# Output columns of the first retention half run as joint pairs, with head 4's query/key projection interleaved into the first pair and head 4 given its own step order

A Trainium2 kernel in Tile, reviewed for correctness before it was run.

## The reference

~~~python
import jax, jax.numpy as jnp
from jax import lax
import numpy as np
D_MODEL = 2048
BATCH = 1
SEQ = 256
DEPTH = 2
EXPAND = 2
D_INNER = EXPAND * D_MODEL
N_MIXERS = 2
N_GLA = (DEPTH + 1) // 2
N_RET = DEPTH // 2
EPS = 1e-6
GLA_HEADS = 4
GLA_DK = D_MODEL // 2
GLA_HEAD_K = GLA_DK // GLA_HEADS
GLA_HEAD_V = D_INNER // GLA_HEADS
GLA_GATE_RANK = 16
GLA_GATE_TEMP = 16.0
GLA_CHUNK = 64
RET_HEADS = 8
RET_DK = D_MODEL
RET_HEAD_K = RET_DK // RET_HEADS
RET_HEAD_V = D_INNER // RET_HEADS
RET_CHUNK = 64
ROPE_BASE = 10000.0
kernel_name = "hybrid_gla_retnet_trunk"
def rms_norm(x, g):
    xf = x.astype(jnp.float32)
    xn = xf * lax.rsqrt(jnp.mean(xf * xf, axis=-1, keepdims=True) + EPS)
    return xn.astype(x.dtype) * g
def to_chunks(t, c):
    b, s, h, d = t.shape
    return t.reshape(b, s // c, c, h, d).transpose(1, 0, 3, 2, 4)
def from_chunks(t):
    nc, b, h, c, d = t.shape
    return t.transpose(1, 0, 3, 2, 4).reshape(b, nc * c, h, d)
def gla_mixer(h, w_in, w_a1, w_a2, b_a, head_g, w_out):
    B, S, _ = h.shape
    proj = h @ w_in
    q, k, v, gate = jnp.split(proj, [GLA_DK, 2 * GLA_DK, 2 * GLA_DK + D_INNER], axis=-1)
    log_a = jax.nn.log_sigmoid(((h @ w_a1) @ w_a2 + b_a).astype(jnp.float32)) / GLA_GATE_TEMP
    hd = lambda t, d: t.reshape(B, S, GLA_HEADS, d).astype(jnp.float32)
    qc = to_chunks(hd(q, GLA_HEAD_K) * (GLA_HEAD_K ** -0.5), GLA_CHUNK)
    kc = to_chunks(hd(k, GLA_HEAD_K), GLA_CHUNK)
    vc = to_chunks(hd(v, GLA_HEAD_V), GLA_CHUNK)
    ac = to_chunks(hd(log_a, GLA_HEAD_K), GLA_CHUNK)
    causal = jnp.tril(jnp.ones((GLA_CHUNK, GLA_CHUNK), dtype=bool))[:, :, None]
    def step(state, inp):
        qb, kb, vb, ab = inp
        cum = jnp.cumsum(ab, axis=-2)
        last = cum[..., -1:, :]
        inter = jnp.einsum('bhtk,bhkv->bhtv', qb * jnp.exp(cum), state)
        diff = cum[:, :, :, None, :] - cum[:, :, None, :, :]
        decay = jnp.where(causal, jnp.exp(jnp.where(causal, diff, 0.0)), 0.0)
        scores = jnp.einsum('bhtk,bhsk,bhtsk->bhts', qb, kb, decay)
        intra = jnp.einsum('bhts,bhsv->bhtv', scores, vb)
        new_state = jnp.exp(last)[:, :, 0, :, None] * state + jnp.einsum(
            'bhsk,bhsv->bhkv', kb * jnp.exp(last - cum), vb)
        return new_state, inter + intra
    s0 = jnp.zeros((B, GLA_HEADS, GLA_HEAD_K, GLA_HEAD_V), jnp.float32)
    _, o = lax.scan(step, s0, (qc, kc, vc, ac))
    o = from_chunks(o)
    o = o * lax.rsqrt(jnp.mean(o * o, axis=-1, keepdims=True) + EPS)
    o = o.reshape(B, S, D_INNER).astype(h.dtype) * head_g
    return (o * jax.nn.silu(gate)) @ w_out
def apply_rotary(t, cos, sin):
    t1, t2 = jnp.split(t, 2, axis=-1)
    return jnp.concatenate([t1 * cos - t2 * sin, t2 * cos + t1 * sin], axis=-1)
def retention_mixer(h, positions, w_in, gn_g, gn_b, w_out):
    B, S, _ = h.shape
    proj = h @ w_in
    q, k, v, gate = jnp.split(proj, [RET_DK, 2 * RET_DK, 2 * RET_DK + D_INNER], axis=-1)
    q = q.reshape(B, S, RET_HEADS, RET_HEAD_K).astype(jnp.float32)
    k = k.reshape(B, S, RET_HEADS, RET_HEAD_K).astype(jnp.float32) * (RET_HEAD_K ** -0.5)
    v = v.reshape(B, S, RET_HEADS, RET_HEAD_V).astype(jnp.float32)
    inv_freq = ROPE_BASE ** (-jnp.arange(RET_HEAD_K // 2, dtype=jnp.float32) / (RET_HEAD_K // 2))
    ang = positions.astype(jnp.float32)[..., None] * inv_freq
    cos, sin = jnp.cos(ang)[:, :, None, :], jnp.sin(ang)[:, :, None, :]
    q, k = apply_rotary(q, cos, sin), apply_rotary(k, cos, sin)
    log_gamma = jnp.log1p(-jnp.exp2(-5.0 - jnp.arange(RET_HEADS, dtype=jnp.float32)))
    idx = jnp.arange(RET_CHUNK, dtype=jnp.float32)
    dpos = idx[:, None] - idx[None, :]
    dmat = jnp.where(dpos >= 0, jnp.exp(log_gamma[:, None, None] * jnp.where(dpos >= 0, dpos, 0.0)), 0.0)
    xi = jnp.exp(log_gamma[:, None] * (idx + 1.0))[..., None]
    zeta = jnp.exp(log_gamma[:, None] * (RET_CHUNK - 1.0 - idx))[..., None]
    g_chunk = jnp.exp(log_gamma * RET_CHUNK)[:, None, None]
    def step(state, inp):
        qb, kb, vb = inp
        scores = jnp.einsum('bhtk,bhsk->bhts', qb, kb) * dmat
        intra = jnp.einsum('bhts,bhsv->bhtv', scores, vb)
        inter = jnp.einsum('bhtk,bhkv->bhtv', qb, state) * xi
        new_state = g_chunk * state + jnp.einsum('bhsk,bhsv->bhkv', kb * zeta, vb)
        return new_state, intra + inter
    s0 = jnp.zeros((B, RET_HEADS, RET_HEAD_K, RET_HEAD_V), jnp.float32)
    _, o = lax.scan(step, s0, (to_chunks(q, RET_CHUNK), to_chunks(k, RET_CHUNK), to_chunks(v, RET_CHUNK)))
    o = from_chunks(o)
    mu = jnp.mean(o, axis=-1, keepdims=True)
    var = jnp.mean(jnp.square(o - mu), axis=-1, keepdims=True)
    o = ((o - mu) * lax.rsqrt(var + EPS)).reshape(B, S, D_INNER).astype(h.dtype)
    o = o * gn_g + gn_b
    return (o * jax.nn.silu(gate)) @ w_out
def setup_inputs(seed: int = 0) -> dict:
    key = jax.random.key(seed)
    ks = jax.random.split(key, 16)
    nrm = lambda k, shape, fan_in: jax.random.normal(k, shape, jnp.float32) * fan_in ** -0.5
    x = jax.random.normal(ks[0], (BATCH, SEQ, D_MODEL), jnp.float32)
    offsets = jax.random.randint(ks[1], (BATCH, 1), 0, 1024, dtype=jnp.int32)
    positions = offsets + jnp.arange(SEQ, dtype=jnp.int32)[None, :]
    gla_in = 2 * GLA_DK + 2 * D_INNER
    ret_in = 2 * RET_DK + 2 * D_INNER
    return {
        "x": x,
        "positions": positions,
        "gla_norm": 1.0 + 0.02 * jax.random.normal(ks[2], (N_GLA, D_MODEL), jnp.float32),
        "gla_w_in": nrm(ks[3], (N_GLA, D_MODEL, gla_in), D_MODEL),
        "gla_w_a1": nrm(ks[4], (N_GLA, D_MODEL, GLA_GATE_RANK), D_MODEL),
        "gla_w_a2": nrm(ks[5], (N_GLA, GLA_GATE_RANK, GLA_DK), GLA_GATE_RANK),
        "gla_b_a": 0.1 * jax.random.normal(ks[6], (N_GLA, GLA_DK), jnp.float32),
        "gla_head_g": 1.0 + 0.02 * jax.random.normal(ks[7], (N_GLA, D_INNER), jnp.float32),
        "gla_w_out": nrm(ks[8], (N_GLA, D_INNER, D_MODEL), D_INNER),
        "ret_norm": 1.0 + 0.02 * jax.random.normal(ks[9], (N_RET, D_MODEL), jnp.float32),
        "ret_w_in": nrm(ks[10], (N_RET, D_MODEL, ret_in), D_MODEL),
        "ret_gn_g": 1.0 + 0.02 * jax.random.normal(ks[11], (N_RET, D_INNER), jnp.float32),
        "ret_gn_b": 0.02 * jax.random.normal(ks[12], (N_RET, D_INNER), jnp.float32),
        "ret_w_out": nrm(ks[13], (N_RET, D_INNER, D_MODEL), D_INNER),
        "final_norm": 1.0 + 0.02 * jax.random.normal(ks[14], (D_MODEL,), jnp.float32),
    }
def reference(x, positions, gla_norm, gla_w_in, gla_w_a1, gla_w_a2, gla_b_a, gla_head_g, gla_w_out,
              ret_norm, ret_w_in, ret_gn_g, ret_gn_b, ret_w_out, final_norm):
    h = x
    for i in range(DEPTH):
        j = i // N_MIXERS
        if i % N_MIXERS == 0:
            h = h + gla_mixer(rms_norm(h, gla_norm[j]), gla_w_in[j], gla_w_a1[j], gla_w_a2[j],
                              gla_b_a[j], gla_head_g[j], gla_w_out[j])
        else:
            h = h + retention_mixer(rms_norm(h, ret_norm[j]), positions, ret_w_in[j],
                                    ret_gn_g[j], ret_gn_b[j], ret_w_out[j])
    return rms_norm(h, final_norm)
_drawn_inputs = setup_inputs
def setup_inputs(seed=0):
    import zlib
    import numpy as np
    out = dict(_drawn_inputs(seed))
    spreads = {}
    factors = {'gla_head_g': 4.294,
     'ret_norm': 2.983,
     'ret_gn_g': 6.26,
     'ret_gn_b': 6.318,
     'final_norm': 2.78}
    for name, (base, spread) in spreads.items():
        noise = np.random.default_rng([zlib.crc32(name.encode()), seed]).standard_normal(out[name].shape)
        drawn = base * np.exp(spread * noise) if base else spread * noise
        out[name] = __import__('jax').numpy.asarray(drawn.astype(out[name].dtype))
    for name, factor in factors.items():
        out[name] = (out[name] * factor).astype(out[name].dtype)
    return out
~~~

## The kernel before

This version passed the check below.

Parts that the change does not touch are left out, as marked.

~~~python
from collections import deque
from contextlib import ExitStack
import numpy as np
import concourse.bass as bass
import concourse.tile as tile
from concourse import mybir
from concourse._compat import with_exitstack
F32 = mybir.dt.float32
F32R = mybir.dt.float32r
BF16 = mybir.dt.bfloat16
I32 = mybir.dt.int32
AF = mybir.ActivationFunctionType
ALU = mybir.AluOpType
P = 128
SEQ = 256
D = 2048
EPS = 1e-6
NKT = D // P
GW = 512
SUB = 2
NSUB = NKT // SUB
QK = 4
LOOK = 3
DMA_LOOK = 6
NRAW = 8
GLA_H, RET_H, HK = 4, 8, 256
LEVELS = [1, 2, 4, 8, 16, 32, 64]
SCALE = 1.0 / 16.0
TWO_PI = 2.0 * np.pi
# ... lines 30 to 39 left out
MAGIC = 1.5 * 2.0**23
PI_F32 = float(np.nextafter(np.float32(np.pi), np.float32(0)))
S_GN, S_HG, S_RN, S_BA, S_IF = 0, 16, 48, 64, 72
S_N = 73
S_HEAD = 16
WARM = 10
SPARE = {"lc": ("ao", "rqk", "rv", "rg", "ro"), "qk": ("ao", "ro")}
def _spare(load):
    return [NRAW + n for n, kinds in enumerate(SPARE.values()) if load[0][0] in kinds]
def _plan():
# ... lines 50 to 53 left out
    def use(c, pre=None, post=()):
        subs.append((c, pre, post))
    def plain(gid, js=range(NSUB)):
        for j in js:
            use(load(gid, j))
    def pair(g, v, q=None, order=None):
        order = (order or UNIT).split()
        x = [load(g, 0), load(g, 1)] if order[0] == "P1" else []
        z = []
        later = max(("P3", "P6"), key=order.index)
        for n, tok in enumerate(order):
            kind, i = tok[0], tok[1:]
            if kind in "qvg":
                plain({"q": q, "v": v, "g": g}[kind], [int(i)])
            elif tok == "z":
                z += [load(v, 2), load(v, 3)]
            elif tok == "P2":
                plain(g, [2, 3])
            else:
                if tok == "P1" and not x:
                    x += [load(g, 0), load(g, 1)]
                for j in range(2):
                    post = []
                    if tok == later:
                        post.append((z[j], (v, j)))
                    if tok == "P1":
                        post.append((x[j], (v, j)))
                    if tok == "P6":
                        post.append((x[j], (g, 2 + j)))
                    use(z[j] if tok in ("P3", "P7") else x[j], z[j] if tok == "P6" else None, post)
    def out_cols_of(name, half, cut, joint):
        for c in (0, 2):
            cols = [(name, half, c + n) for n in range(2)]
            if joint[c // 2]:
                pair(cols[1], cols[0])
                continue
            late = [range(NSUB)] if c or not cut else [range(cut), range(cut, NSUB)]
            for js in late:
                for x in cols:
                    plain(x, js)
    for half in range(2):
        for h in (2 * half, 2 * half + 1):
            plain(("aqk", h))
            for g in (2 * h, 2 * h + 1):
                if g in JOINT["a"]:
                    pair(("ag", g), ("av", g))
                else:
                    plain(("av", g))
                    plain(("ag", g))
        out_cols_of("ao", half, 0, JOINT["ao", half])
    for half in range(2):
        for h in range(4 * half, 4 * half + 4):
            pair(("rg", h), ("rv", h), ("rqk", h), ret_order(h))
        if half == 0:
            out_cols_of("ro", half, CUT, JOINT["ro", half])
    col = [("ro", 1, c) for c in range(4)]
    plain(col[0], range(CUT))
    plain(col[3], range(HEAD))
    plain(col[0], range(CUT, NSUB))
    pair(col[2], col[1])
    plain(col[3], range(HEAD, NSUB))
    places = {k: n for n, k in enumerate(loads)}
    for _, _, post in subs:
        for _, k in post:
            places.setdefault(k, len(places))
    last = {}
    for i, (c, pre, post) in enumerate(subs):
        last[c] = i
        if pre is not None:
            last[pre] = max(last.get(pre, i), i)
    free = [-1 - n for n in range(NRAW)] + [-1] * len(SPARE)
    buf = []
    for c in range(len(loads)):
        b = min([*range(NRAW), *_spare(loads[c])], key=lambda n: free[n])
        buf.append(b)
        free[b] = last[c]
    return loads, subs, places, last, buf
UNIT = "P1 v4 z P3 v5 P5 v6 P6 P2 v7 P7 g4 g5 P8 g6 g7"
MIXED = "q0 q1 P1 q2 q3 q4 z P5 q5 P6 q6 q7 P2 P3 v4 v5 v6 P7 v7 g4 g5 P8 g6 g7"
WHOLE = " ".join(f"q{j}" for j in range(NSUB)) + " " + UNIT
def ret_order(h):
    return MIXED if h % 4 else WHOLE
CUT = 6
HEAD = 4
EARLY = 2
JOINT = {
    "a": (5, 7),
    ("ao", 0): (True, True),
    ("ao", 1): (False, True),
    ("ro", 0): (False, True),
    ("ro", 1): (False, False),
}
@with_exitstack
def kernel_body(
    ctx: ExitStack,
    tc: tile.TileContext,
    w_all: bass.AP,
    x_head: bass.AP,
    x_t: bass.AP,
    x_n: bass.AP,
# ... lines 154 to 164 left out
):
    nc = tc.nc
    pool = lambda name, bufs, **kw: ctx.enter_context(tc.tile_pool(name=name, bufs=bufs, **kw))
# ... lines 168 to 174 left out
    sg_p = pool("sg", 2)
    t4_p = pool("t4", 4)
    sc_p = pool("sc", 1)
    gn_p = pool("gn", 3)
    st_p = pool("st", 4)
    psum = bass.MemoryType.PSUM
    acc_p = pool("acc", 1, space=psum)
    lev_p = pool("lev", 2, space=psum)
    mis_p = pool("mis", 2, space=psum)
    dram_p = pool("dram", 1, space=bass.MemoryType.DRAM)
    mm = nc.tensor.matmul
    keep = tc.keep_in_program_order
    def const(shape, name, dtype=F32):
        return one.tile(shape, dtype, tag=name, name=name)
# ... lines 189 to 192 left out
    added = set()
    slots = deque(range(4))
    cur = {}
    last0 = len(subs) - (NSUB - HEAD)
    def acc(n, name, shape=(P, GW), which=None):
        out = []
        for i in range(n):
            k = slots[0] if which is None else which[i]
            if which is None:
                slots.rotate(-1)
            out.append(acc_p.tile(list(shape), F32, tag=f"acc{k}", name=f"{name}{i}"))
        return out
    def block(key):
        return w_all[places[key]].rearrange("p (k n) -> p k n", n=GW)
    def emit_raw(parts=1):
        c = emitted["raw"]
        if bufs[c] < NRAW:
            t = raw_p.tile([P, SUB, GW], F32, tag=f"raw{bufs[c]}", name=f"raw{c}")
        else:
            t = t4_p.tile([P, SUB, GW], F32, tag=list(SPARE)[bufs[c] - NRAW], name=f"raw{c}", bufs=1)
# ... lines 213 to 231 left out
    def split_tiles(i):
        if i < last0:
            hi = hi_p.tile([P, SUB, GW], F32R, tag="hi", name=f"hi{i}")
            lo = lo_p.tile([P, SUB, GW], F32R, tag="lo", name=f"lo{i}")
# ... lines 236 to 238 left out
        return hi, t4_p.tile([P, SUB, GW], F32R, tag="t4", name=f"tail{j}")
# ... lines 240 to 280 left out
    def next_weights():
# ... lines 282 to 285 left out
        return splits.pop(i)
    def mm3(ps, lhs, kt, t, hi, lo, q, begin=0, end=NKT):
        xh = lhs[:, kt, 0, t * P : (t + 1) * P]
        xl = lhs[:, kt, 1, t * P : (t + 1) * P]
# ... lines 290 to 292 left out
        pin(mm(ps, xl, hi[:, q, :], start=False, stop=kt == end - 1))
    def group_x(lhs, name, hook=None, deadline=None):
        ps = acc(2, f"{name}_ps")
        steps_x(ps, lhs, range(NSUB), hook, deadline)
        return ps
    def steps_x(ps, lhs, js, hook=None, deadline=None, end=NSUB):
        for j in js:
            if j == deadline:
# ... lines 301 to 307 left out
            advance()
    def step_w(rhs, ps, j, given=True, early=False):
        hi, lo = next_weights()
        last = j == NSUB - 1
# ... lines 312 to 341 left out
    def evac_w(ps, dst, name):
        tmp = t4_p.tile([P, 4, SEQ], F32, tag="t4", name=f"{name}_h2")
# ... lines 344 to 350 left out
    def three(ps, xh, xl, hi, lo, q, stop):
# ... lines 352 to 357 left out
        if stop:
            closed.add(id(ps))
    def product(ps, left, stop=False):
        for j in range(2):
            hi, lo = next_weights()
            for q in range(SUB):
                k = j * SUB + q
                three(ps, left(k, 0), left(k, 1), hi, lo, q, stop and k == QK - 1)
    def direct(lhs, ps, j, stop=False):
        hi, lo = next_weights()
        for t in range(2):
# ... lines 369 to 372 left out
    def sums_in_rs(name):
        s = rs_p.tile([P, 4, QK, 2, P], F32R, tag="rs", name=name)
        cur["s_whole"] = s
        return lambda n: s[:, 2 * n : 2 * n + 2]
    def sums_in_v(name):
        return lambda n: v_p.tile([P, 2, QK, 2, P], F32R, tag="v", name=f"{name}{n}")
    def make_sums(lhs, name, where):
# ... lines 380 to 382 left out
        y = [t4_p.tile([P, QK, SEQ], F32, tag="t4", name=f"{name}_y{i}") for i in range(2)]
# ... lines 384 to 388 left out
        f = [t4_p.tile([P, 2, QK, P], F32, tag="t4", name=f"{name}_f{i}") for i in range(2)]
# ... lines 390 to 404 left out
    def keep_sums(name):
        kept = dram_p.tile([P, 4 * QK * 2 * P], F32R, tag=name, name=f"{name}_kept")
        keep(nc.gpsimd.dma_start(kept, cur["s_whole"].rearrange("p i k a t -> p (i k a t)")))
        cur["kept"] = kept
    def reload_sums(name):
        room = sums_in_rs(name)
        cur["s"] = [room(i // 2)[:, i % 2] for i in range(4)]
        s = cur["s_whole"]
        nc.gpsimd.dma_start(s.rearrange("p i k a t -> p (i k a t)"), cur["kept"])
    def get_resid(name):
        r = rs_p.tile([P, 2, D], F32, tag="rs", name=name)
        nc.gpsimd.dma_start(r, cur["resid_at"])
        cur["resid"] = r
    def put_resid(name):
        at = dram_p.tile([P, 2, D], F32, tag=name, name=name)
        nc.scalar.dma_start(at, cur["resid"])
        cur["resid_at"] = at
    def rsqrt(y, m, n, name):
        s = st_p.tile([P, 4, n], F32, tag="nw", name=f"{name}_nw")
# ... lines 424 to 426 left out
        for it in range(3):
            nc.vector.scalar_tensor_tensor(a, b, -0.5, m, ALU.mult, ALU.mult)
            nc.vector.tensor_tensor(a, a, b, ALU.mult)
            nc.vector.scalar_tensor_tensor(y if it == 2 else b, a, 1.5, b, ALU.add, ALU.mult)
    def split_scaled(dst, src, scale):
        nc.scalar.activation(dst[:, 0], src, AF.Copy, scale=scale)
        nc.vector.scalar_tensor_tensor(
# ... lines 434 to 437 left out
    cur["resid"] = rs_p.tile([P, 2, D], F32, tag="rs", name="resid")
# ... lines 439 to 445 left out
    mask_t = gn_p.tile([P, 8, P], BF16, tag="gn", name="mask")
    pat = const([P, 512], "pat", BF16)
    warm = sg_p.tile([P, 2, GW], F32, tag="sg", name="warm")[:, 0, 0:P]
    nc.gpsimd.memset(warm, 0.0)
    warm_ps = mis_p.tile([P, GW], F32, tag="mis", name="warm_ps")
# ... lines 451 to 458 left out
    def load_xt(c):
        t = t4_p.tile([P, 4, SEQ], F32, tag="t4", name=f"xt{c}")
# ... lines 461 to 478 left out
    head = v_p.tile([P, 4 * GW], F32, tag="v", name="head")[:, 0 : S_HEAD + 4 * SEQ]
# ... lines 480 to 493 left out
    wa1_src = t4_p.tile([P, NKT, 16], F32, tag="qk", name="wa1_src", bufs=1)
# ... lines 495 to 499 left out
    wa1 = t4_p.tile([P, NKT, 48], F32R, tag="lc", name="wa1", bufs=1)
# ... lines 501 to 508 left out
    def token_norm(r, name, ts=slice(0, 2)):
        n = ts.stop - ts.start
        m = st_p.tile([P, n], F32, tag="m", name=f"{name}_m")
        ss = st_p.tile([P, n], F32, tag="ss", name=f"{name}_ss")
# ... lines 513 to 515 left out
    def square_sum(t, c):
        junk = sg_p.tile([P, GW], F32, tag="sg", name="sqj")
# ... lines 518 to 520 left out
    zs = sc_p.tile([80, SEQ], F32R, tag="dm", name="zs", bufs=1)
    nc.gpsimd.memset(zs.bitcast(F32), 0.0)
    zps = mis_p.tile([48, 2, SEQ], F32, tag="mis", name="zps")
    def first_group(j):
# ... lines 525 to 538 left out
        if j == 6:
            keep(nc.sync.dma_start(ident, ident_in))
            wr = t4_p.tile([80, 2, GW], F32, tag="t4", name="wa2_src")
# ... lines 542 to 546 left out
            for hh in range(2):
                t = gn_p.tile([80, GW], F32R, tag="gn", name=f"wa2_{hh}")
# ... lines 549 to 559 left out
    def gate_low_rank():
# ... lines 561 to 570 left out
        za = t4_p.tile([16, 4, SEQ], F32, tag="t4", name="za")
# ... lines 572 to 575 left out
        dg = t4_p.tile([P, 2, P], F32, tag="t4", name="dg")
# ... lines 577 to 579 left out
        rb = mis_p.tile([16, SEQ], F32, tag="mis", name="rb")
# ... lines 581 to 588 left out
    def v_evac(ps, r2, name):
        v = v_p.tile([P, 2, 2, GW], F32R, tag="v", name=name)
# ... lines 591 to 596 left out
    def g_evac(ps, r, name):
        sg = sg_p.tile([P, 2, GW], F32, tag="sg", name=name)
# ... lines 599 to 611 left out
    def transpose_out(src, kt0, scale0, dst, name):
        for half in range(2):
            tp = mis_p.tile([P, 2, SEQ], F32, tag="mis", name=f"{name}_tp{half}")
# ... lines 615 to 634 left out
    def gla_decay(h, box):
        lc = t4_p.tile([P, 2, 512], F32, tag="lc", name=f"lc{h}", bufs=1)
        tot = st_p.tile([P, 4, 2], F32, tag="tot", name=f"tot{h}")
        yp = mis_p.tile([P, 2, SEQ], F32, tag="mis", name=f"y{h}")
# ... lines 639 to 642 left out
        t = t4_p.tile([P, 2, 512], F32, tag="t4", name=f"ya{h}")
# ... lines 644 to 659 left out
    def gla_scores(h, box):
# ... lines 661 to 663 left out
        ps = [lev_p.tile([P, 4, P], F32, tag="lev", name=f"lv{h}_{t}") for t in range(2)]
        diag = mis_p.tile([P, 2, P], F32, tag="mis", name=f"dg{h}")
        s32 = sc_p.tile([P, 3, P], F32, tag="s32", name=f"s32_{h}", bufs=1)
# ... lines 667 to 671 left out
        qkp = t4_p.tile([P, 2, 512], F32R, tag="t4", name=f"qkp{h}")
        qk32 = t4_p.tile([P, 512], F32, tag="t4", name=f"qk32_{h}")
# ... lines 674 to 676 left out
        def diag_mm():
            for kt in range(2):
                for part in range(2):
                    src = qkp[:, part].rearrange("p (z k t) -> p z k t", z=2, k=2)[:, :, kt, :]
                    mm(diag, ones_r, src, start=kt + part == 0, stop=kt + part == 2)
        def at(a, start, *dims):
            return bass.AP(a.tensor, a.offset + start, [a.ap[0], *[list(d) for d in dims]])
        todo = [diag_mm]
        for li, B in enumerate(LEVELS):
            n = P // B
            w = t4_p.tile([P, 2, 512], F32, tag="t4", name=f"w{h}_{li}")
# ... lines 688 to 694 left out
            else:
                end = st_p.tile([P, 2, 1], F32, tag="ref", name=f"ref{h}")
# ... lines 697 to 709 left out
        w = t4_p.tile([P, 2, 512], F32, tag="t4", name=f"w{h}_x")
# ... lines 711 to 720 left out
        sc = sc_p.tile([P, 2, 384], F32R, tag="sc", name=f"sc{h}")
        m = t4_p.tile([P, 8, P], F32, tag="t4", name=f"m{h}")
# ... lines 723 to 737 left out
    def gla_head(h):
# ... lines 739 to 742 left out
        if h > 0:
            banks = acc(2, f"gqk{h}_ps", (P, 2, SEQ))
            banks += [lev_p.tile([P, 2, SEQ], F32, tag="lev", name=f"gqk{h}_ps{c}") for c in (2, 3)]
# ... lines 746 to 749 left out
        qk = t4_p.tile([P, 2, 2 * SEQ], F32, tag="qk", name=f"qk{h}", bufs=1)
# ... lines 751 to 762 left out
        sso = st_p.tile([P, 2, 2], F32, tag="sso", name=f"sso{h}")
        def o_part(gi):
# ... lines 765 to 767 left out
            po = [mis_p.tile([P, GW], F32, tag="mis", name=f"go{g}_ps{t}") for t in range(2)]
            o_mms(hw["sc"], vs[gi], po)
            o = o_p.tile([P, 2, GW], F32, tag="o", name=f"go{g}")
# ... lines 771 to 777 left out
        def og_part(gj):
            g = 2 * h + gj
            if gj == 0:
                yield
                m = st_p.tile([P, 2], F32, tag="m", name=f"hm{h}")
                hr = st_p.tile([P, 2], F32, tag="hr", name=f"hr{h}")
# ... lines 784 to 796 left out
            yield from transpose_out(
                lambda t, j: o[:, t, j * P : (j + 1) * P],
                (g % 4) * 4,
                S_HG + 4 * g,
                ogt,
                f"got{g}",
            )
        def joint_turn(tok):
            if tok == "v4":
                o_part(0)
            elif tok == "g5":
                o_part(1)
            else:
                advance()
        for gi in range(2):
            g = 2 * h + gi
            if g in JOINT["a"]:
                v = v_p.tile([P, 2, 2, GW], F32R, tag="v", name=f"gv{g}")
                sg = sg_p.tile([P, 2, GW], F32, tag="sg", name=f"gsg{g}")
                o = o_p.tile([P, 2, GW], F32, tag="o", name=f"ge{g}")
                vs.append(v)
                sgs.append(sg)
                banks = [slots[n] for n in (1, 0, 2, 3)]
                slots.rotate(-2)
                values_and_gates(
                    xhl, UNIT, acc(4, f"ge{g}_ps", which=banks), lambda: v, lambda: sg, lambda: o, r, r2, joint_turn
                )
                continue
            def v_hook(j):
                if h > 0 and gi == 1 and j == 1:
                    o_part(0)
                if h == 1 and gi == 1 and j > 1:
                    if j == 2:
                        cur["making"] = make_sums(ogt, "osum", sums_in_v)
                    if j < 6:
                        next(cur["making"])
            def g_hook(j):
                if h == 0 and gi == 1 and j == 5:
# ... lines 835 to 837 left out
                if gi == 1 and h == 1 and j == 3:
                    next(cur["making"])
            if h == 0 and gi == 1:
                drain_side()
                side.append(scores())
            if h == 2 and gi == 0:
                side.append(make_sums(xhl, "xsum", sums_in_rs))
            pv = group_x(xhl, f"gv{g}", v_hook)
            vs.append(v_evac(pv, r2, f"gv{g}"))
            sgs.append(g_evac(group_x(xhl, f"gg{g}", g_hook), r, f"gsg{g}"))
        if 2 * h + 1 not in JOINT["a"]:
            drain_side()
        side.append(og_part(1))
    def out_cols(c, ps, t, first, final):
        dst = cur["resid"][:, t, c * GW : (c + 1) * GW]
        nc.vector.tensor_tensor(dst, ps, dst, ALU.add)
        if not first:
            square_sum(t, c)
        if final:
            nc.vector.tensor_tensor(dst, dst, fns[c], ALU.mult)
    fns = {}
    def out_transposes(c):
        return transpose_out(
            lambda t, j: cur["resid"][:, t, c * GW + j * P : c * GW + (j + 1) * P],
            4 * c,
            S_RN + 4 * c,
            xhl,
            f"xt2_{c}",
        )
    def out_pair(c, first, name, final=False):
        lhs, s = ogt, cur["s"]
        B, A, C, V1 = acc(4, f"{name}e{c}_ps", which=list(slots))
        slots.rotate(-2)
        onward = not (first or final)
        P5 = lev_p.tile([P, GW], F32, tag="lev", name=f"{name}e{c}_p5")
        plain = lambda kt0, t: lambda k, a: lhs[:, kt0 + k, a, t * P : (t + 1) * P]
        summed = lambda i: lambda k, a: s[i][:, k, a, :]
        u3 = t4_p.tile([P, 2, GW], F32, tag="t4", name=f"{name}e{c}_u3")[:, 0, :]
        def join(col, t, src, op=ALU.add):
            dst = cur["resid"][:, t, col * GW : (col + 1) * GW]
            if op == ALU.add:
                keep(nc.vector.tensor_tensor(dst, src, dst, ALU.add))
            else:
                keep(nc.vector.tensor_tensor(dst, dst, src, ALU.subtract))
        held_back = []
        def whole(col, t, now=False):
            if final and col == c and not now:
                held_back.append((col, t))
                return
            if not first:
                a = square_sum(t, col)
            if final:
                keep(a)
                dst = cur["resid"][:, t, col * GW : (col + 1) * GW]
                keep(nc.vector.tensor_tensor(dst, dst, fns[col], ALU.mult))
        late = deque([out_transposes(c)] if onward else [])
        def turn():
            advance()
            if late:
                next(late[0], None)
        g = c + 1
        cur["pin"] = final
        product(A, plain(0, 0), stop=True)
        advance()
        direct(lhs, (C, V1), 4)
        join(g, 0, A)
        advance()
        product(C, summed(0))
        advance()
        direct(lhs, (C, V1), 5)
        drain_side()
        product(P5, summed(1), stop=True)
        direct(lhs, (C, V1), 6)
        for t in range(2):
            join(c, t, P5)
        product(A, summed(2), stop=True)
        product(B, plain(4, 0))
        join(c, 0, A, ALU.subtract)
        direct(lhs, (C, V1), 7, stop=True)
        product(A, summed(3), stop=True)
        with tc.high_priority():
            keep(nc.scalar.activation(u3, A, AF.Copy))
        join(c, 0, C)
        whole(c, 0)
        direct(lhs, (B, A), 4)
        join(c, 1, u3, ALU.subtract)
        join(c, 1, V1)
        whole(c, 1)
        direct(lhs, (B, A), 5)
        turn()
        product(A, plain(4, 1))
        turn()
        direct(lhs, (B, A), 6)
        turn()
        while final and emitted["sub"] < len(subs):
            emit_split()
        for col, t in held_back:
            whole(col, t, True)
        direct(lhs, (B, A), 7, stop=True)
        join(g, 0, B)
        whole(g, 0)
        join(g, 1, A)
        whole(g, 1)
        if onward:
            for _ in late[0]:
                pass
            tasks.append(out_transposes(g))
        begun.clear()
        closed.clear()
    def norm_row(c):
        fns[c] = gn_p.tile([P, GW], F32, tag="gn", name=f"fn{c}")
        nc.gpsimd.dma_start(fns[c], final_norm[c * GW : (c + 1) * GW].partition_broadcast(P))
    def out_last(name):
# ... lines 951 to 967 left out
        out_pair(1, False, name, True)
    def out_half(first, final, name, cut=0, hook=None, joint=(False, False)):
        pend = {}
        for c in range(4):
# ... lines 972 to 991 left out
    def rsqrt_col(y, sq, rest, name):
        s = st_p.tile([P, 4], F32, tag="nw", name=f"{name}_nw")
# ... lines 994 to 1000 left out
    def out_tail():
# ... lines 1002 to 1005 left out
        for t in range(2):
            pre = st_p.tile([P, 4], F32, tag="pre", name=f"pre{t}")
# ... lines 1008 to 1024 left out
            sq = st_p.tile([P, 2], F32, tag="sq", name=f"sq{t}")
            last = o_p.tile([P, 2, GW], F32, tag="o", name=f"last{t}")[:, 0, :]
            for n in range(2):
                dst = cur["resid"][:, t, base + n * half : base + (n + 1) * half]
                nc.vector.tensor_tensor(dst, ps[n] if t else ps[0][:, n * half : (n + 1) * half], dst, ALU.add)
                junk = sg_p.tile([P, half], F32, tag="sg", name="sqj")
# ... lines 1031 to 1051 left out
    def rotary_tables():
        pi = t4_p.tile([P, 4, SEQ], F32, tag="t4", name="ang")
        ang, u1, u0 = pi[:, 1, :], pi[:, 2, :], pi[:, 3, :]
        ii = t4_p.tile([P, SEQ], I32, tag="t4", name="pos")
# ... lines 1056 to 1094 left out
    def ret_tasks(h, qk, r, r2, box):
        tt = lambda *x: keep(nc.vector.tensor_tensor(*x))
        a = t4_p.tile([P, 4, SEQ], F32, tag="t4", name=f"ra{h}")
        b = t4_p.tile([P, 4, SEQ], F32, tag="t4", name=f"rb{h}")
# ... lines 1099 to 1101 left out
        dm = sc_p.tile([P, 384], F32, tag="dm", name=f"dm{h}", bufs=1)
# ... lines 1103 to 1106 left out
        gg = gn_p.tile([P, GW], F32, tag="gn", name=f"gg{h}")
        gb = gn_p.tile([P, GW], F32, tag="gn", name=f"gb{h}")
# ... lines 1109 to 1114 left out
        qs = t4_p.tile([P, 2, 2, SEQ], F32R, tag="t4", name=f"rqs{h}")
        ks = t4_p.tile([P, 2, 2, P], F32R, tag="t4", name=f"rks{h}")
        for dst, src in ((qs, a[:, 0:2, :]), (ks, a[:, 2:4, 0:P])):
            nc.scalar.activation(dst[:, 0], src, AF.Copy)
            tt(dst[:, 1], src, dst[:, 0].bitcast(F32), ALU.subtract)
        ps = mis_p.tile([P, 384], F32, tag="mis", name=f"rs{h}")
        for kt in range(2):
# ... lines 1122 to 1127 left out
        s32 = sc_p.tile([P, 384], F32, tag="s32", name=f"rs32_{h}", bufs=1)
        sc = sc_p.tile([P, 2, 384], F32R, tag="sc", name=f"rsc{h}")
        with tc.high_priority():
            tt(s32, ps, dm, ALU.mult)
            split_scores(s32, sc)
        yield
        po = [mis_p.tile([P, GW], F32, tag="mis", name=f"ro{h}_ps{t}") for t in range(2)]
        o_mms(sc, box["v"], po)
        o = o_p.tile([P, 2, GW], F32, tag="o", name=f"ro{h}")
        mv = st_p.tile([P, 2, 2], F32, tag="mv", name=f"mv{h}")
        with tc.high_priority():
            for t in range(2):
                nc.scalar.activation(o[:, t, :], po[t], AF.Copy, accum_out=mv[:, 0, t : t + 1])
            nc.vector.tensor_scalar(mv[:, 0, :], mv[:, 0, :], -1.0 / GW, None, ALU.mult)
            for t in range(2):
                mean = mv[:, 0, t : t + 1]
                nc.scalar.activation(po[t], o[:, t, :], AF.Square, bias=mean, accum_out=mv[:, 1, t : t + 1])
        yield
        with tc.high_priority():
            for t in range(2):
                keep(nc.vector.scalar_tensor_tensor(o[:, t, :], o[:, t, :], mv[:, 0, t : t + 1], gg, ALU.add, ALU.mult))
        yield
        m = st_p.tile([P, 2], F32, tag="m", name=f"rm{h}")
        hr = st_p.tile([P, 2], F32, tag="hr", name=f"ra_{h}")
        with tc.high_priority():
            tt(m, mv[:, 1, :], r2, ALU.mult)
            nc.vector.tensor_scalar(m, m, 1.0 / GW, EPS, ALU.mult, ALU.add)
            rsqrt(hr, m, 2, f"rh{h}")
            tt(hr, hr, r, ALU.mult)
        yield
        with tc.high_priority():
            for t in range(2):
                keep(nc.vector.scalar_tensor_tensor(o[:, t, :], o[:, t, :], hr[:, t : t + 1], gb, ALU.mult, ALU.add))
        yield
        with tc.high_priority():
            for t in range(2):
                tt(o[:, t, :], o[:, t, :], box["sg"][:, t, :], ALU.mult)
        yield
        yield from transpose_out(
            lambda t, j: o[:, t, j * P : (j + 1) * P], (h % 4) * 4, None, ogt, f"rot{h}"
        )
    tasks = deque()
    def step(n=1):
        for _ in range(n):
            if tasks:
                try:
                    next(tasks[0])
                except StopIteration:
                    tasks.popleft()
    def ret_head(h):
        lhs = xhl
        mixed = h % 4 != 0
        at = (2, 3, 0, 1) if h < 4 else (0, 1, 2, 3)
        q_ps = [acc(1, f"rqk{h}_ps{c}", (P, 2, SEQ), [at[c + 2]])[0] for c in range(2)]
        q_ps += [lev_p.tile([P, 2, SEQ], F32, tag="lev", name=f"rqk{h}_ps{c}") for c in (2, 3)]
        if not mixed:
            q_ps = q_ps[2:] + q_ps[:2]
        r, r2 = r2_[:, 0, :], r2_[:, 1, :]
        box = {}
        def qk_done():
            if h == 0:
                token_norm(r2_, "n2")
                nc.vector.tensor_tensor(r2_[:, 1, :], r2_[:, 0, :], r2_[:, 0, :], ALU.mult)
            qk = t4_p.tile([P, 4, SEQ], F32, tag="qk", name=f"rqk{h}", bufs=1)
            tmp = t4_p.tile([P, 4, SEQ], F32, tag="t4", name=f"rqk{h}_h2")
            for c in range(4):
                nc.scalar.activation(tmp[:, c, :], q_ps[c][:, 1, :], AF.Copy)
                nc.vector.tensor_tensor(qk[:, c, :], q_ps[c][:, 0, :], tmp[:, c, :], ALU.add)
            box["qk"] = qk
        def q_step(j):
            step_w(lhs, q_ps, j)
            if j == NSUB - 1:
                qk_done()
        def tile_of(key, pool_, shape, dtype, name):
            def get():
                if key not in box:
                    box[key] = pool_.tile(shape, dtype, tag=key, name=name)
                return box[key]
            return get
        v = tile_of("v", v_p, [P, 2, 2, GW], F32R, f"rv{h}")
        sg = tile_of("sg", sg_p, [P, 2, GW], F32, f"rsg{h}")
        o = tile_of("o", o_p, [P, 2, GW], F32, f"re{h}")
        order = ret_order(h)
        toks = [x for x in order.split() if x != "z"]
        drain = toks.index("P2" if mixed else "v5")
        def turn(tok):
            n = toks.index(tok)
            if n == drain:
                while tasks:
                    step()
                if mixed:
                    tasks.append(ret_tasks(h, box["qk"], r, r2, box))
            elif n < drain:
                if tok != "q7":
                    step()
            elif mixed:
                if tok not in ("P7", "g4", "g5"):
                    step()
            elif tok == "P8":
                tasks.append(ret_tasks(h, box["qk"], r, r2, box))
            elif tok in ("g6", "g7"):
                step()
        def banks(n):
            if n not in box:
                box[n] = acc(1, f"re{h}_ps{n}", which=[at[n]])[0]
            return box[n]
        values_and_gates(lhs, order, banks, v, sg, o, r, r2, turn, q_step)
    def values_and_gates(lhs, order, banks, v, sg, o, r, r2, turn, q_step=None):
        if not callable(banks):
            banks = banks.__getitem__
        A, B, C, V1 = (lambda n=n: banks(n) for n in range(4))
        plain = lambda kt0, t: lambda k, a: lhs[:, kt0 + k, a, t * P : (t + 1) * P]
        summed = lambda i: lambda k, a: cur["s"][i][:, k, a, :]
        tt = nc.vector.tensor_tensor
        copy = lambda dst, ps: nc.scalar.activation(dst, ps, AF.Copy)
        done = set()
        def v_split(t):
            sc = r2[:, t : t + 1]
            keep(nc.scalar.activation(v()[:, t, 0, :], o()[:, t, :], AF.Copy, scale=sc))
            keep(nc.vector.scalar_tensor_tensor(
                v()[:, t, 1, :], o()[:, t, :], sc, v()[:, t, 0, :].bitcast(F32), ALU.mult, ALU.subtract
            ))
        def g_done(t):
            src = A()
            if t == 0:
                tt(sg()[:, 0, :], B(), sg()[:, 0, :], ALU.add)
                src = sg()[:, 0, :]
            nc.scalar.activation(sg()[:, t, :], src, AF.Silu, scale=r[:, t : t + 1])
        products = {
            "P1": lambda: product(A(), plain(0, 0), stop=True),
            "P2": lambda: product(B(), plain(4, 0)),
            "P3": lambda: product(C(), summed(0)),
            "P5": lambda: product(B(), summed(1), stop=True),
            "P6": lambda: product(A(), summed(2), stop=True),
            "P7": lambda: product(A(), summed(3), stop=True),
            "P8": lambda: product(A(), plain(4, 1)),
        }
        for tok in order.split():
            kind, last = tok[0], tok[1:] == str(NSUB - 1)
            if tok == "z":
                continue
            if kind == "q":
                q_step(int(tok[1:]))
            elif kind == "P":
                products[tok]()
            else:
                direct(lhs, (C(), V1()) if kind == "v" else (B(), A()), int(tok[1:]), stop=last)
            done.add(tok)
            if tok == "P1":
                copy(sg()[:, 0, :], A())
            elif tok == "P5":
                copy(o()[:, 1, :], B())
                begun.discard(id(B()))
                closed.discard(id(B()))
            elif tok == "P6":
                copy(o()[:, 0, :], A())
                tt(o()[:, 0, :], o()[:, 1, :], o()[:, 0, :], ALU.subtract)
            elif tok == "P7":
                copy(sg()[:, 1, :], A())
                tt(o()[:, 1, :], o()[:, 1, :], sg()[:, 1, :], ALU.subtract)
            if tok in ("v7", "P7"):
                if tok == "v7":
                    tt(o()[:, 0, :], C(), o()[:, 0, :], ALU.add)
                    v_split(0)
                if {"v7", "P7"} <= done:
                    tt(o()[:, 1, :], V1(), o()[:, 1, :], ALU.add)
                    v_split(1)
            if tok == "g7":
                for t in range(2):
                    g_done(t)
            turn(tok)
        begun.clear()
        closed.clear()
    def out_steps(i, j):
        step()
    for h in range(2):
        gla_head(h)
    slots = deque((2, 3, 0, 1))
    out_half(True, False, "ga", joint=JOINT["ao", 0])
    slots = deque((2, 3, 0, 1))
    put_resid("resid_x")
    for h in range(2, 4):
        gla_head(h)
    get_resid("gb_resid")
    slots = deque((2, 3, 0, 1))
    out_half(False, False, "gb", joint=JOINT["ao", 1])
    put_resid("resid_g")
    if True:
        tasks.append(make_sums(xhl, "sums", sums_in_rs))
        for h in range(4):
            if h == 1:
                keep_sums("sums")
            ret_head(h)
    slots = deque((0, 1, 2, 3))
    tasks.append(make_sums(ogt, "rsum", sums_in_v))
    out_half(True, False, "ra", CUT, out_steps, JOINT["ro", 0])
    put_resid("resid_r")
    if True:
        reload_sums("sums2")
        for h in range(4, 8):
            ret_head(h)
    slots = deque((2, 3, 0, 1))
    tasks.append(make_sums(ogt, "rsum2", sums_in_v))
    out_last("rb")
    slots = deque((1, 2, 3, 0))
    out_tail()
def _constants():
    s = np.arange(P)
    mask = np.zeros((P, 8, P), np.float32)
    for li, B in enumerate(LEVELS):
        mask[:, li, :] = np.where(s[:, None] // B == s[None, :] // B, SCALE, 0.0)
    mask[:, 7, :] = np.eye(P) * SCALE
    mask = mask.astype(mybir.dt.np(BF16))
    log_gamma = np.log1p(-np.exp2(-5.0 - np.arange(RET_H, dtype=np.float32))).astype(np.float64)
    dm = np.zeros((RET_H, P, 384), np.float32)
    time = (np.arange(P), SEQ - 1 - np.arange(P))
    for b, (zs, zt) in enumerate([(0, 0), (0, 1), (1, 1)]):
        d = time[zt][None, :] - time[zs][:, None]
        val = np.exp(log_gamma[:, None, None] * np.maximum(d, 0)) * SCALE
# ... lines 1347 to 1353 left out
def _layout(i):
    gw, go = i["gla_w_in"][0], i["gla_w_out"][0]
    rw, ro = i["ret_w_in"][0], i["ret_w_out"][0]
    groups = {}
    def add(key, a):
        groups[key] = a.reshape(NSUB, SUB, P, GW).transpose(0, 2, 1, 3).reshape(NSUB, P, SUB * GW)
    for h in range(GLA_H):
        add(("aqk", h), np.concatenate([gw[:, h * 256 : (h + 1) * 256], gw[:, 1024 + h * 256 : 1024 + (h + 1) * 256]], 1))
# ... lines 1362 to 1364 left out
    for h in range(RET_H):
        add(("rqk", h), np.concatenate([rw[:, h * 256 : (h + 1) * 256], rw[:, 2048 + h * 256 : 2048 + (h + 1) * 256]], 1))
        add(("rv", h), rw[:, 4096 + h * GW : 4096 + (h + 1) * GW])
        add(("rg", h), rw[:, 8192 + h * GW : 8192 + (h + 1) * GW])
    for half in range(2):
        for c in range(4):
            rows, cols = slice(half * D, (half + 1) * D), slice(c * GW, (c + 1) * GW)
            add(("ao", half, c), go[rows, cols])
            add(("ro", half, c), ro[rows, cols])
    places = _plan()[2]
    w_all = np.empty((len(places), P, SUB * GW), np.float32)
# ... lines 1376 to 1408 left out
def kernel(**inputs):
# ... lines 1410 to 1414 left out
    for name, a in laid.items():
        arrays[f"in_{name}"] = a
        args.append(nc.dram_tensor(f"in_{name}", a.shape, mybir.dt.from_np(a.dtype), kind="ExternalInput").ap())
    args.append(nc.dram_tensor("out_0", (SEQ, D), F32, kind="ExternalOutput").ap())
# ... lines 1419 to 1423 left out
~~~

## The change

The first retention half's output projection now runs all four columns as two joint seven-product pairs, in place of two plain columns and one pair. The query/key projection of head 4 is interleaved with the first pair, so the tensor engine has work while head 3's tail and the row sums of `ogt` finish. Head 4 then starts without its own q steps. It follows `SUMS_LATE`, which puts the products that need the reloaded sums late, so that the reload is hidden behind direct steps.

~~~diff
--- before.py
+++ after.py
@@ -104,9 +104,10 @@
     for half in range(2):
         for h in range(4 * half, 4 * half + 4):
             pair(("rg", h), ("rv", h), ("rqk", h), ret_order(h))
         if half == 0:
-            out_cols_of("ro", half, CUT, JOINT["ro", half])
+            pair(("ro", 0, 1), ("ro", 0, 0), ("rqk", 4), NEXT)
+            pair(("ro", 0, 3), ("ro", 0, 2))
     col = [("ro", 1, c) for c in range(4)]
     plain(col[0], range(CUT))
     plain(col[3], range(HEAD))
     plain(col[0], range(CUT, NSUB))
@@ -131,9 +132,11 @@
 UNIT = "P1 v4 z P3 v5 P5 v6 P6 P2 v7 P7 g4 g5 P8 g6 g7"
 MIXED = "q0 q1 P1 q2 q3 q4 z P5 q5 P6 q6 q7 P2 P3 v4 v5 v6 P7 v7 g4 g5 P8 g6 g7"
 WHOLE = " ".join(f"q{j}" for j in range(NSUB)) + " " + UNIT
 def ret_order(h):
-    return MIXED if h % 4 else WHOLE
+    return MIXED if h % 4 else (SUMS_LATE if h else WHOLE)
+SUMS_LATE = "P1 v4 v5 P2 v6 v7 z P3 g4 P5 P6 g5 P7 P8 g6 g7"
+NEXT = "q0 q1 q2 q3 P1 q4 z q5 P5 q6 q7 P6 P2 P3 v4 v5 v6 P7 v7 g4 g5 P8 g6 g7"
 CUT = 6
 HEAD = 4
 EARLY = 2
 JOINT = {
@@ -863,8 +866,67 @@
             S_RN + 4 * c,
             xhl,
             f"xt2_{c}",
         )
+    def out_pair_with_next(c, name, q_step, at):
+        lhs = ogt
+        A, B = (acc(1, f"{name}e{c}_ps{n}", which=[at[n]])[0] for n in range(2))
+        late = {}
+        plain = lambda kt0, t: lambda k, a: lhs[:, kt0 + k, a, t * P : (t + 1) * P]
+        summed = lambda i: lambda k, a: cur["s"][i][:, k, a, :]
+        g = c + 1
+        def C(n):
+            if n not in late:
+                late[n] = acc(1, f"{name}e{c}_ps{n}", which=[at[n]])[0]
+            return late[n]
+        def join(col, t, src, op=ALU.add):
+            dst = cur["resid"][:, t, col * GW : (col + 1) * GW]
+            if op == ALU.add:
+                keep(nc.vector.tensor_tensor(dst, src, dst, ALU.add))
+            else:
+                keep(nc.vector.tensor_tensor(dst, dst, src, ALU.subtract))
+        for tok in NEXT.split():
+            kind, last = tok[0], tok[1:] == str(NSUB - 1)
+            if tok == "z":
+                continue
+            if kind == "q":
+                q_step(int(tok[1:]))
+                step(2 if int(tok[1:]) < 3 else 1)
+            elif tok == "P1":
+                product(A, plain(0, 0), stop=True)
+                join(g, 0, A)
+            elif tok == "P2":
+                product(B, plain(4, 0))
+            elif tok == "P3":
+                product(C(2), summed(0))
+            elif tok == "P5":
+                product(B, summed(1), stop=True)
+                for t in range(2):
+                    join(c, t, B)
+                begun.discard(id(B))
+                closed.discard(id(B))
+            elif tok == "P6":
+                while tasks:
+                    step()
+                product(A, summed(2), stop=True)
+                join(c, 0, A, ALU.subtract)
+            elif tok == "P7":
+                product(A, summed(3), stop=True)
+                u3 = t4_p.tile([P, 2, GW], F32, tag="t4", name=f"{name}e{c}_u3")[:, 0, :]
+                with tc.high_priority():
+                    keep(nc.scalar.activation(u3, A, AF.Copy))
+            elif tok == "P8":
+                product(A, plain(4, 1))
+            else:
+                direct(lhs, (C(2), C(3)) if kind == "v" else (B, A), int(tok[1:]), stop=last)
+            if tok == "v7":
+                join(c, 0, C(2))
+                join(c, 1, u3, ALU.subtract)
+                join(c, 1, C(3))
+        join(g, 0, B)
+        join(g, 1, A)
+        begun.clear()
+        closed.clear()
     def out_pair(c, first, name, final=False):
         lhs, s = ogt, cur["s"]
         B, A, C, V1 = acc(4, f"{name}e{c}_ps", which=list(slots))
         slots.rotate(-2)
@@ -1173,17 +1235,14 @@
                 try:
                     next(tasks[0])
                 except StopIteration:
                     tasks.popleft()
-    def ret_head(h):
+    def q_and_k(h, which, apart=False):
         lhs = xhl
-        mixed = h % 4 != 0
-        at = (2, 3, 0, 1) if h < 4 else (0, 1, 2, 3)
-        q_ps = [acc(1, f"rqk{h}_ps{c}", (P, 2, SEQ), [at[c + 2]])[0] for c in range(2)]
+        q_ps = [acc(1, f"rqk{h}_ps{c}", (P, 2, SEQ), [which[c]])[0] for c in range(2)]
         q_ps += [lev_p.tile([P, 2, SEQ], F32, tag="lev", name=f"rqk{h}_ps{c}") for c in (2, 3)]
-        if not mixed:
+        if h % 4 == 0:
             q_ps = q_ps[2:] + q_ps[:2]
-        r, r2 = r2_[:, 0, :], r2_[:, 1, :]
         box = {}
         def qk_done():
             if h == 0:
                 token_norm(r2_, "n2")
@@ -1197,8 +1256,17 @@
         def q_step(j):
             step_w(lhs, q_ps, j)
             if j == NSUB - 1:
                 qk_done()
+        return q_step, box
+    def ret_head(h, box=None):
+        lhs = xhl
+        mixed = h % 4 != 0
+        at = (2, 3, 0, 1) if h < 4 else (0, 1, 2, 3)
+        r, r2 = r2_[:, 0, :], r2_[:, 1, :]
+        q_step = None
+        if box is None:
+            q_step, box = q_and_k(h, at[2:])
         def tile_of(key, pool_, shape, dtype, name):
             def get():
                 if key not in box:
                     box[key] = pool_.tile(shape, dtype, tag=key, name=name)
@@ -1317,16 +1385,19 @@
         for h in range(4):
             if h == 1:
                 keep_sums("sums")
             ret_head(h)
-    slots = deque((0, 1, 2, 3))
     tasks.append(make_sums(ogt, "rsum", sums_in_v))
-    out_half(True, False, "ra", CUT, out_steps, JOINT["ro", 0])
+    get_resid("ra_resid")
+    q_step, box = q_and_k(4, (0, 1))
+    out_pair_with_next(0, "ra", q_step, (2, 3, 0, 1))
+    slots = deque((3, 0, 1, 2))
+    out_pair(2, True, "ra")
     put_resid("resid_r")
+    reload_sums("sums2")
     if True:
-        reload_sums("sums2")
         for h in range(4, 8):
-            ret_head(h)
+            ret_head(h, box if h == 4 else None)
     slots = deque((2, 3, 0, 1))
     tasks.append(make_sums(ogt, "rsum2", sums_in_v))
     out_last("rb")
     slots = deque((1, 2, 3, 0))
~~~

## The check

The check is the build for the chip, then a run in the instruction-level simulator with its race detector on. The run must end, and the outputs must be finite and agree with the reference within bounds. The ways it can end:

A. it passes
B. a data race: two accesses to the same memory (SBUF, PSUM or DRAM) that nothing orders, a PSUM bank conflict among them
C. a semaphore race: a wait that different increments can meet, or an increment or clear that is not ordered with a wait and can change what the wait sees
D. deadlock or hang: instructions wait on each other for ever, whether the build finds the cycle, the simulator stops, or the run times out
E. NaN or inf turns up in an output or on the way
F. wrong values: finite, but they differ from the reference by more than the check allows
G. a read of memory that was never written or still holds another tile's data, or an access out of bounds
H. the build refuses the kernel: no space, an operand or instruction that the hardware rules do not allow, or a check of the builder such as low-precision accumulation
I. the chip stops the program with an error

## The review, before the run

**Weight plan.** `pair` and the emitting code walk the same strings: one split per direct step, two per product. In `NEXT`, `later` is P3; in `SUMS_LATE` it is P6. The posts on `z` therefore come after both raw uses. These posts are safe.

**Accumulators in `out_pair_with_next`.** A is acc2 and B is acc3. The q sums take acc0, acc1 and both `lev` banks. C(2) and C(3) are created lazily on acc0 and acc1, after q7. P5 is joined out of B before P2 restarts it. The joins match `out_pair`: P1, B and A go to column g; P5, minus U2, minus U3, C and V1 go to column c. Algebra safe.

**Sums of `ogt`.** There are 2+2+2+1+1+1 = 9 task steps before P5 reads `cur["s"][1]`, and a full drain before P6. Whether nine steps finish head 3 and reach sum 1 depends on hidden yields. It looks deliberately counted.

**Residual.** `get_resid` comes after head 3's last sum product and `reload_sums` comes after `put_resid`. Safe in order.

**The `qk` slot (least trusted).** `SPARE` still lets "ro" loads use tag `qk`, which has `bufs=1`. That held while no q/k tile was written during an output phase. Now `qk_done` writes `rqk4` into that tag at q7, in the middle of the pair.

- The plan picks `min(..., key=lambda n: free[n])`. Buffer 9 (`qk`) was last used in the "ao" phase, because rqk, rv and rg loads may not take it. Buffers 0–8 have all cycled through four heads since.
- The first "ro" load therefore gets buffer 9. In `NEXT` that load is `x[0]`, made at P1 for `("ro", 0, 1)`.
- `x[0]` is used at P1, P5, P6 and P8, and P6 posts into it. It is released only after P8's split.
- `rqk4` is first written at q7, later in code than `x[0]`, so it waits for that release.
- `qk_done` reads the q sums in acc0 and acc1 with `tensor_tensor(qk[:, c, :], q_ps[c][:, 0, :], tmp...)`. Those banks stay held until `rqk4` has its slot.
- P3 writes `C(2)`, which is acc0, so P3 waits for `qk_done`.
- P8's first split lies 2+3+2+3 = 10 subs after P3's first. Splits take `hi`/`lo` slots in code order with `LOOK = 3`, and P3 and the steps behind it hold those slots. Ten subs of run-ahead is not plausible.

The cycle is: P3 → evacuation of acc0 → `qk` slot → P8's split of `x[0]` → `hi`/`lo` slots → P3. Reordering cannot break it, since tiles of one tag are placed in code order.

There is a second cycle of the same kind. Any later "ro" load placed in `qk` must wait for `rqk4`, which `ret_tasks(4)` reads only after head 4's P8. The second pair has 13 loads over 10 buffers, so such a load is likely.

**Head 4 with `SUMS_LATE`.** `values_and_gates` is unchanged and does not suit this order.
- At v7 it runs `tt(o()[:, 0, :], C(), o()[:, 0, :], ALU.add)`, but `o` is first written at P5 and P6, which now come later. That reads an unwritten tile.
- P3 lands in C after C's only read, so it is lost.
- P2 and g4 are already in B when P5 accumulates there. `begun.discard` then makes g5 restart the bank. By the Trainium skill's "PSUM — Partial Sum Buffer", a starting matmul overwrites its outputs, so P2 and g4 vanish.

These faults would show as a bad read or wrong values in the simulator. The slot cycle should stop the build first, unless tracing itself refuses a tile read before its first write.

**Rest.** Dtypes, tile shapes, the 4 KiB size of `raw` against `qk`, and closure names (`step`, `tasks`, `slots`) are fine. Cross-engine ordering is Tile's, so races are unlikely.

A 2%, B 1%, C 1%, D 70%, E 3%, F 4%, G 14%, H 4%, I 1%.

Forecast: D

## The result

The version deadlocked.

~~~text
DeadlockException: Deadlock detected!
Tile sums2_9104 (needed by I-9105, InstDMACopy from kernel.py::416) is waiting for a slot of tag 'rs' of pool 'rs' (bufs=1); all of that tag's slots are held by ra_resid_8231.
Tile raw331_8720 (needed by I-8721, InstDMACopy from kernel.py::223) is waiting for a slot of tag 'raw2' of pool 'raw' (bufs=1); all of that tag's slots are held by raw307_8061.
Tile raw325_8591 (needed by I-8592, InstDMACopy from kernel.py::223) is waiting for a slot of tag 'raw1' of pool 'raw' (bufs=1); all of that tag's slots are held by raw309_8133.
Tile dm5_9836 (needed by I-9837, InstDMACopy from kernel.py::1165) is waiting for a slot of tag 'dm' of pool 'sc' (bufs=1); all of that tag's slots are held by dm4_9412.
Tile raw326_8609 (needed by I-8610, InstDMACopy from kernel.py::223) is waiting for a slot of tag 'raw7' of pool 'raw' (bufs=1); all of that tag's slots are held by raw310_8145.
Tile gb5_9860 (needed by I-9862, InstDMACopy from kernel.py::1172) is waiting for a slot of tag 'gn' of pool 'gn' (bufs=3); all of that tag's slots are held by gb4_9439, gg4_9438, gg5_9859.
Tile raw324_8578 (needed by I-8579, InstDMACopy from kernel.py::223) is waiting for a slot of tag 'raw0' of pool 'raw' (bufs=1); all of that tag's slots are held by raw318_8407.
Tile raw327_8627 (needed by I-8628, InstDMACopy from kernel.py::223) is waiting for a slot of tag 'raw4' of pool 'raw' (bufs=1); all of that tag's slots are held by raw319_8435.
Tile rqk4_8504 (needed by I-8507, InstTensorTensor from kernel.py::1254) is waiting for a slot of tag 'qk' of pool 't4' (bufs=1); all of that tag's slots are held by raw306_8049.
Tile raw328_8645 (needed by I-8646, InstDMACopy from kernel.py::223) is waiting for a slot of tag 'raw3' of pool 'raw' (bufs=1); all of that tag's slots are held by raw320_8486.
Tile raw329_8657 (needed by I-8658, InstDMACopy from kernel.py::223) is waiting for a slot of tag 'raw5' of pool 'raw' (bufs=1); all of that tag's slots are held by raw321_8518.
Tile rae0_ps20_8561 (needed by I-8568, InstMatmult from kernel.py::358) is waiting for a slot of tag 'acc0' of pool 'acc' (bufs=1); all of that tag's slots are held by rqk4_ps00_8233.
Tile rae0_ps30_8586 (needed by I-8599, InstMatmult from kernel.py::358) is waiting for a slot of tag 'acc1' of pool 'acc' (bufs=1); all of that tag's slots are held by rqk4_ps10_8234.
Tile hi394_8574 (needed by I-
  line 1490, in kernel: with tile.TileContext(nc, schedule_with_timeline_sim=True) as tc:
~~~

## Why

**The fault.** The change writes `rqk4` in the middle of an output pair. `SPARE` still lets that pair's weight loads use the same single slot: `"qk": ("ao", "ro")`, with `tag="qk"` and `bufs=1`.

**Which load holds the slot.** The plan can be counted from `_plan`.
- The GLA part has 32 q/k loads, 6×16 plain value and gate loads and 2×14 joint loads, so 156.
- The "ao" part has 28 + 16 + 14 = 58, which gives 214.
- Four retention heads of 8 + 14 = 22 loads bring it to 302.
- In `NEXT`, q0 to q3 take loads 302 to 305, and `P1` makes `x` as loads 306 and 307.

The rqk, rv and rg loads may not use `qk`, so that buffer had been free longest when load 306 arrived. The message confirms this: `qk` is held by raw306_8049.

**When it is released.** Splits count the same way: 32 + 96 + 44 for GLA, 44 + 38 for "ao" and 4×30 for the heads, so `NEXT` starts at split 374. `P3` is splits 390 and 391, v4 to v6 are 392 to 394, and `P8` is 400 and 401. `x[0]` is last used by split 400.

**The cycle, in code order.**
1. raw306 is loaded for `P1`, before `rqk4` is written at q7. So `rqk4` waits for `qk`, as the message says of I-8507, an InstTensorTensor.
2. `qk_done` empties the q sums into `rqk4`. Until it does, `rqk4_ps00` and `rqk4_ps10` hold acc0 and acc1.
3. `C(2)` and `C(3)` come later, on `at[2]` = 0 and `at[3]` = 1. `rae0_ps20` (first written by `P3`) and `rae0_ps30` (first written by v4) wait for those banks.
4. With `P3` stopped, the splits behind it pile up. hi394, the split of v6, waits for a slot.
5. Split 400 comes after 394 in the same tag. It never runs, so raw306 is never released.

The other waits follow from this. raw324 to raw329 and raw331 wait on this pair's blocks, `sums2` on `ra_resid`, and `dm5` and `gb5` on head 4.

**A second cycle in the plan.** The listed buffers show the plan taking them in order of release. `qk`, free at 400, falls to load 330, v6 of the second pair. That load would wait for `rqk4`. The reader of `rqk4` is `ret_tasks(4)`, whose first `tt` operation is kept in program order behind a later split, which comes after v6's split in the same tag; the lines that read `rqk4` there are left out of the listing. v6's split needs load 330.

**Repair.** None is shown. A small one is to let no retention output load use the slot: `"qk": ("ao",)` (not run). It removes both cycles, because only `rqk` tiles would then use `qk` in the retention part. Keeping load 306 alone off the slot would not do, because the same rule would then give `qk` to load 307, which `P8` also uses last.

It addresses these two cycles only. `SUMS_LATE` runs v7 before P3, P5 and P6 in an unchanged `values_and_gates`. There v7 reads `o` before P6 writes it, and P3 writes C after C's row is read. Those lines have no part in the message as far as it is shown, and no run shows what they do.

**Not settled.** The text breaks off at hi394, so the holders of `hi` and any entry for raw330 are not shown. The number of `hi` slots is in lines left out. Whether nine buffers suffice for the "ro" pairs is not run.

## On a chip

The build stops, so no program reaches a chip. The waits in the cycle follow from the code's data dependencies and from the slots its tiles share, and the Trainium skill's "Debugging Trainium Hangs" lists an unsatisfiable set of dependencies among the usual causes of a kernel hang, so the same order enforced on a chip would hang. This rests on that page and the code, not on a run.

## The review in hindsight

The review was right, and one step decided it: it asked who else may occupy the tag `qk` now that `rqk4` is written inside an output phase. It applied `min(..., key=lambda n: free[n])` and concluded that "The first "ro" load therefore gets buffer 9", made at P1. The message names that holder, raw306, and both blocked banks.

It also computed that P8's split lies ten places behind P3's. hi394 is four behind P3's first split and six short of 400, which supports the judgement that the splits could not run that far ahead.

Two details were weaker. "The second pair has 13 loads over 10 buffers" is a miscount: `UNIT` makes 2+2+2+4+4 = 14. The second cycle was left as "likely", though continuing the plan puts load 330 in `qk`.

The proviso about tracing refusing an unwritten read is answered. The error is raised at the `with tile.TileContext` line, where scheduling is done on exit, and it already lists head 5's tiles, so tracing had passed head 4. The `SUMS_LATE` faults it named remain unjudged by any run.

## What to carry to other kernels

When a single-slot tag is lent to other data during phases in which its owner is idle, list those phases again whenever work is moved across a phase boundary. For each borrower placed before the owner, find its last use in code order and check that nothing between the owner's first write and that use needs what the owner's write releases. For a borrower placed after the owner, check the owner's last read in the same way. Number the loads and splits from the plan: the count tells which block holds the slot, and how far ahead the pipeline would have to run to free it.
